# A change to a kernel

A Trainium2 kernel in raw Bass. Each change is traced through the code before it is run; then its result is given, and at the end why.

## The inputs

From the reference program:

~~~python
D_MODEL = 1024
BATCH = 1
SEQ = 1024
DEPTH = 1
N_MEM = 256
Q_BLOCK = 128
RMS_EPS = 1e-6
NEG_INF = -1e30
ROPE_THETA = 10000.0
POS_OFFSET_MAX = 1024
DIFF_HEADS = 8
DIFF_HALF_DIM = 32
DIFF_V_DIM = 2 * DIFF_HALF_DIM
DIFF_QK_WIDTH = DIFF_HEADS * 2 * DIFF_HALF_DIM
DIFF_WIDTH = DIFF_HEADS * DIFF_V_DIM
MLA_HEADS = 8
MLA_Q_RANK = 256
MLA_KV_RANK = 128
MLA_NOPE_DIM = 64
MLA_ROPE_DIM = 32
MLA_QK_DIM = MLA_NOPE_DIM + MLA_ROPE_DIM
MLA_V_DIM = 64
MLA_WIDTH = MLA_HEADS * MLA_V_DIM
MIX_WIDTH = DIFF_WIDTH + MLA_WIDTH
IN_SPLITS = (DIFF_QK_WIDTH,
             2 * DIFF_QK_WIDTH,
             2 * DIFF_QK_WIDTH + DIFF_WIDTH,
             2 * DIFF_QK_WIDTH + DIFF_WIDTH + MLA_Q_RANK,
             2 * DIFF_QK_WIDTH + DIFF_WIDTH + MLA_Q_RANK + MLA_KV_RANK)
IN_PROJ_WIDTH = IN_SPLITS[-1] + MLA_ROPE_DIM
MEM_HEADS = 4
MEM_HEAD_DIM = 128
MEM_WIDTH = MEM_HEADS * MEM_HEAD_DIM
N_GROUPS = 4
EXPERTS_PER_GROUP = 8
N_EXPERTS = N_GROUPS * EXPERTS_PER_GROUP
def setup_inputs(seed=0):
    out = dict(first_inputs(seed))
    for name, value in second_inputs(seed + 1).items():
        if name != "x":
            out[name + "_2"] = value
    return out
def setup_inputs(seed=0):
    import zlib
    import numpy as np
    out = dict(_drawn_inputs(seed))
    spreads = {}
    factors = {'diff_lambda_k2': 7.369,
     'norm_cross_g': 5.804,
     'norm_mem_g': 4.333,
     'b_group_router': 11.488,
     'b_expert_router': 3.342,
     'fox_q_gain_2': 7.179,
     'fox_k_gain_2': 8.0,
     'mlstm_i_bias_2': 200.0,
     'mlstm_h_gain_2': 4.057,
     'swa_q_gain_2': 8.0,
     'swa_k_gain_2': 8.0,
     'swa_sinks_2': 200.0,
     'rel_bias_2': 3.206}
    for name, (base, spread) in spreads.items():
        noise = np.random.default_rng([zlib.crc32(name.encode()), seed]).standard_normal(out[name].shape)
        drawn = base * np.exp(spread * noise) if base else spread * noise
        out[name] = jnp.asarray(drawn.astype(out[name].dtype))
    for name, factor in factors.items():
        out[name] = (out[name] * factor).astype(out[name].dtype)
    return out
~~~

## The kernel

This version passes the check below. Parts that the changes do not touch are left out, as marked.

~~~python
from contextlib import ExitStack
import numpy as np
import concourse.bass as bass
from concourse import mybir
F32 = mybir.dt.float32
F32R = mybir.dt.float32r
I32 = mybir.dt.int32
U32 = mybir.dt.uint32
ALU = mybir.AluOpType
ACT = mybir.ActivationFunctionType
AX = mybir.AxisListType.X
P = 128
S = 1024
D = 1024
ST = S // P
# ... lines 16 to 24 left out
MLA_W = MLA_HEADS * MLA_V
# ... lines 26 to 29 left out
MEM_T, MEM_HEADS, MEM_HD = 256, 4, 128
MEM_W = MEM_HEADS * MEM_HD
# ... lines 32 to 41 left out
HD = 64
C_FQ, C_FF, C_CU, C_MQ, C_MI, C_MO, C_SQ = 0, 768, 772, 1540, 2308, 2316, 2572
# ... lines 44 to 65 left out
        self.sem, self.total, self.start, self.count = sem, 0, 0, 0
# ... lines 67 to 78 left out
class Core:
    def __init__(self, nc, ctx, dram, out, scratch):
        self.nc, self.ctx, self.dram, self.out = nc, ctx, dram, out
        self.scratch = scratch
        self.chains, self.names = {}, {}
        sb = self.sb
        self.banks = [[ctx.enter_context(nc.semaphore(f"bank{n}_{i}")) for i in range(SEMS)] for n in range(2)]
# ... lines 86 to 98 left out
        self.expert_highs = ctx.enter_context(nc.semaphore("expert_up_highs"))
        self.expert_lows = ctx.enter_context(nc.semaphore("expert_up_lows"))
        self.up_weights_in = ctx.enter_context(nc.semaphore("up_weights_in"))
        self.halves_out = [ctx.enter_context(nc.semaphore(f"halves_out_{n}")) for n in ("first", "sums", "second")]
# ... lines 103 to 116 left out
        self.branch_weights_in = [ctx.enter_context(nc.semaphore(f"branch_weights_in{b}")) for b in range(2)]
        self.down_in = ctx.enter_context(nc.semaphore("down_in"))
        self.raw_in = [ctx.enter_context(nc.semaphore(f"expert_weights_in{s}")) for s in range(RAW + RAW_DOWN)]
# ... lines 120 to 125 stand in the diff
        self.ident = sb("ident", [P, P])
        self.ones = sb("ones", [P, P])
        self.ones64 = sb("ones64", [P, P])
# ... lines 129 to 138 left out
    def sb(self, name, shape, dt=F32, ctx=None):
        return (ctx or self.ctx).enter_context(self.nc.sbuf_tensor(self.unused(name), shape, dt))
    def ps(self, name, shape, ctx):
        return ctx.enter_context(self.nc.psum_tensor(self.unused(name), shape, F32))
    def phase(self):
        self.bank, self.taken = 1 - self.bank, 0
        other = [s.num for s in self.banks[1 - self.bank]]
        self.nc.gpsimd.sem_clear(range(min(other), max(other) + 1))
        return ExitStack()
    def sems(self, phase, names):
        n = len(names.split())
        got = self.banks[self.bank][self.taken:self.taken + n]
        assert len(got) == n, phase
        self.taken += n
        return got
# ... lines 154 to 156 left out
    def own(self, engine_name, engine):
# ... lines 158 to 201 left out
    steps(0, per_round, before=False, own=True)
# ... lines 203 to 206 left out
def norm_turn(k, phase, X, tiles, gain, HT, rows_out=None, rows_gain=None, save=None):
    nc = k.nc
    pairs = tiles // 2
    with k.phase() as ctx:
# ... lines 211 to 214 left out
        plain = [tile[:].rearrange("p (c s) -> p c s", s=P) for tile in junk]
        if rows_out is not None:
            row_gain = k.sb(f"{phase}_row_gain", [P, D], ctx=ctx)
            gained = [k.sb(f"{phase}_gained{b}", [P, D], ctx=ctx) for b in range(2)]
            row_gain_in, rows_made = k.sems(phase, "row_gain_in rows_made")
        even_squares, odd_squares, mean_ready, root_ready, rstd_ready, scaled_ready, turns, stored, kept0, kept1, highs, lows0, lows1, passed = k.sems(
# ... lines 221 to 330 left out
        raw = [k.sb(f"{phase}_w{b}", [P, kc, P], ctx=ctx) for b in range(2)]
        paired = isinstance(src, tuple)
        weights = [pair(k, f"{phase}_ws{b}", [P, kc, P], ctx) for b in range(2)] if paired else raw
        stage = [k.sb(f"{phase}_stage{b}", [P, tokens], F32R if low is not None else F32, ctx) for b in range(2)]
        low_stage = [k.sb(f"{phase}_low{b}", [P, tokens], F32R, ctx) for b in range(2)] if low is not None else None
        acc = [k.ps(f"{phase}_acc{b}", [P, max(tokens, HALF)], ctx) for b in range(2)]
# ... lines 337 to 341 left out
        w_in0, w_in1, products, split, passed, evacuated, stored0, stored1, highs = k.sems(
            phase, "w_in0 w_in1 products split passed evacuated stored0 stored1 highs")
        stores = 1 if low is None else 2
        w_in, stored = (w_in0, w_in1), (stored0, stored1)
# ... lines 346 to 348 left out
        def chunks(engine, body, start=0):
# ... lines 350 to 466 left out
def project_tokens(k, phase, loads, n_cols, src, kc, dest, tiles=ST):
# ... lines 468 to 472 left out
        acc = [k.ps(f"{phase}_acc{b}", [P, 2 * HALF], ctx) for b in range(2)]
        w_in, copied, products, evacuated, passed = k.sems(phase, "w_in copied products evacuated passed")
# ... lines 475 to 519 left out
def project_values(k, phase, loads, n_cols, src, places, spare=None):
# ... lines 521 to 526 left out
        raw = spare if spare is not None else k.sb(f"{phase}_w", [P, 2, per, n_cols], ctx=ctx)
        w = pair(k, f"{phase}_ws", [P, KD, n_cols], ctx)
        acc = [k.ps(f"{phase}_acc{b}", [P, count, HALF], ctx) for b in range(2)]
        w_in0, w_in1, w_in2, w_in3, highs, lows, products, evacuated = k.sems(
            phase, "w_in0 w_in1 w_in2 w_in3 highs lows products evacuated")
# ... lines 532 to 573 left out
        raw = [k.sb(f"{phase}_w{b}", [P, kc, P], ctx=ctx) for b in range(2)]
# ... lines 575 to 580 left out
        acc = [k.ps(f"{phase}_acc{b}", [P, S], ctx) for b in range(2)]
        turned = [k.ps(f"{phase}_turned{b}", [P, ST, P], ctx) for b in range(2)]
        w_in0, w_in1, products, split, src_split, passed, evacuated, turns, added = k.sems(
            phase, "w_in0 w_in1 products split src_split passed evacuated turns added")
# ... lines 585 to 659 left out
        raw = [k.sb(f"ft_w{c}", [P, DIFF_W], ctx=ctx) for c in range(RING)]
        w = pair(k, "ft_ws", [P, KD, DIFF_W], ctx)
        junk = k.sb("ft_junk", [P, D], ctx=ctx)
        plain = k.sb("ft_plain", [P, KD, P], ctx=ctx)
# ... lines 664 to 669 left out
        acc = [k.ps(f"ft_acc{b}", [P, DIFF_W], ctx) for b in range(2)]
# ... lines 671 to 900 left out
    N, N_LATENT, KPE, FIRST_DIFF, HEADS_BEHIND = 12, 3, 3, 4, 5
    scale = MLA_QK ** -0.5
    with k.phase() as ctx:
        raw = [k.sb(f"fr_w{b}", [P, KD, P], ctx=ctx) for b in range(2)]
        weights = [pair(k, f"fr_ws{b}", [P, KD, P], ctx) for b in range(2)]
        stage = [k.sb(f"fr_stage{b}", [P, S], F32R, ctx) for b in range(2)]
# ... lines 907 to 917 left out
        norm = k.X[:, 6:8, :]
# ... lines 919 to 923 left out
        acc = [k.ps(f"fr_acc{b}", [P, S], ctx) for b in range(2)]
# ... lines 925 to 932 left out
        w_loaded, stored, q_stored = (w_in0, w_in1), (stored0, stored1), (q_stored0, q_stored1)
# ... lines 934 to 939 left out
        def left(j):
            return (squared, j + 1) if j < N_LATENT else (kpe_made, 3) if j == KPE else (
                (stage_lows, j - FIRST_DIFF + 1) if j < N else (values, 2 * (j - N) + 2))
# ... lines 943 to 1230 left out
        for tiles, col, sources in ((dq[b], 0, (high, high, low)), (dk[b], DIFF_QK, (high, low, high))):
# ... lines 1232 to 1239 left out
    N = DIFF_HEADS * ST
# ... lines 1241 to 1250 left out
        scores = [k.ps(f"twin_scores{n}", [P, S], ctx) for n in range(2)]
# ... lines 1252 to 1254 left out
        products, shifted, diff_exps, latent_exps, weighed, mixed, turns, copied, values, inverted, scaled, first_highs, first_lows, latent_highs, latent_lows = k.sems(
            "twin", "products shifted diff_exps latent_exps weighed mixed turns copied values inverted scaled first_highs first_lows latent_highs latent_lows")
# ... lines 1257 to 1456 left out
        raw = [*(qt[:, n, :] for n in range(4)), scaled[:]]
# ... lines 1458 to 1464 left out
        acc = k.ps("mix_acc", [P, D], ctx)
# ... lines 1466 to 1788 left out
        H = pair(k, "mix_h", [P, KD, S], ctx)
        first_tokens(k, H, vd)
        vm = k.sb("vm", [P, ST, MLA_W], ctx=ctx)
# ... lines 1792 to 1799 left out
        kv, mem, raw = memory_views(memory)
        km = k.sb("mem_k", [P, MEM_HEADS, MEM_T], ctx=ctx)
        vm = k.sb("mem_v", [P, MEM_T // P, MEM_W], ctx=ctx)
# ... lines 1803 to 1814 left out
        scores = k.ps("cross_scores", [P, MEM_HEADS, MEM_T], ctx)
        shared = k.ps("cross_shared", [P, 2 * MEM_HEADS, P], ctx)
        acc = k.ps("cross_acc", [P, D], ctx)
        turned = k.ps("cross_turned", [P, KD, P], ctx)
        head_cols, routed_cols = shared[:, 0:MEM_HEADS, :], shared[:, MEM_HEADS, 0:R]
        keys = [tile[:, 2 * n:2 * n + 2, :].rearrange("p a m -> p (a m)")[:, 0:MEM_T] if tile is scores else
                tile[:, 4 * n:4 * n + 2, :].rearrange("p a m -> p (a m)") for tile in (turned, scores) for n in range(2)]
# ... lines 1822 to 2081 left out
def route(k, logits, slots, weights, spare_rows, slot_of_block, rows, raw, first_up, load_main):
    nc = k.nc
    E, G, EG = EXPERTS, GROUPS, PER_GROUP
    with k.phase() as ctx:
        sb = lambda name, shape, dt=F32: k.sb(f"route_{name}", shape, dt, ctx=ctx)
# ... lines 2087 to 2092 left out
        first = [sb(f"first{c}", [P, ST]) for c in range(2)]
        eq = sb("eq", [P, ST, EG])
        hot_e = [sb(f"hot_e{c}", [P, ST, EG]) for c in range(2)]
        ratio, total = sb("ratio", [P, ST]), sb("total", [P, ST])
# ... lines 2097 to 2107 left out
        lane, own = sb("lane", [P, 1]), sb("own", [P, ST, E])
# ... lines 2109 to 2118 left out
        made, rounded, shifted, exped, hot_made, ranked, blocks_made, tokens_made, lanes_made, tabled, slotted, gathers = k.sems(
            "route", "made rounded shifted exped hot_made ranked blocks_made tokens_made lanes_made tabled slotted gathers")
# ... lines 2121 to 2281 left out
    N = len(SEQUENCE)
# ... lines 2283 to 2299 left out
        stored, up_highs, up_lows = (stored0, stored1), k.expert_highs, k.expert_lows
# ... lines 2301 to 2534 left out
def mixer_ahead(k):
    with ExitStack() as ahead:
        sb = lambda name, shape: k.sb(f"ahead_{name}", shape, ctx=ahead)
        pair(k, "ahead_h", [P, KD, S], ahead)
        sb("up_raw0", [P, 2, KD, P])
        sb("fox_y", [P, 2, S])
        ml_y, swa_y = sb("ml_y", [P, 2, S]), sb("swa_y", [P, 4, S])
        sb("head_gains", [P, 9])
        sb("a_col", [P, ST, 4])
        sb("floor_col", [P, ST, 4])
        sb("v2", [P, ST, 3 * P])
        sb("vm", [P, ST, 4, HD + 1])
        sb("sinks", [P, 8])
        sb("mixer_pad", [P, 8])
        raw = [sb(f"mt_w{b}", [P, 5 * P]) for b in range(1, 4)]
# ... lines 2550 to 2552 left out
    for col, at, n in ((C_FV, 0, 256), (C_SV, 256, 128), (C_MV, 384, 256)):
# ... lines 2554 to 2563 left out
def mixer_rows(k, HT, vm, biases, sinks, spare, raw):
    nc = k.nc
    H, B, W2 = 4, 32, 3 * P
    w_in = k.dram["w_in_2"][0]
    normed, plain, sigmoid = "normed", "plain", "sigmoid"
    chunks = [("gates", None, None, 0)]
    chunks += [(normed, c * P, k.scratch["fox_qk"][c * P:(c + 1) * P, :], c) for c in range(4)]
    chunks += [(normed, C_SQ + c * P, k.scratch["swa_qk"][c * P:(c + 1) * P, :], 4 + c) for c in range(5)]
    chunks += [(plain, C_CU + c * P, k.scratch["plain"][c * P:(c + 1) * P, :], 0) for c in range(10)]
# ... lines 2573 to 2581 stand in the diff
        index = k.sb("wb_index", [B, 1], ctx=ctx)
        rel = k.sb("wb_rel", [B, 8], ctx=ctx)
        hot = k.sb("wb_hot", [B, W2], ctx=ctx)
        bucket = k.sb("wb_bucket", [B, W2], ctx=ctx)
# ... lines 2586 to 2605 stand in the diff
        late_tile, sum_tile = (y.rearrange("p a (b n) -> p (a b) n", n=HALF) for y in (spare[0][:, :, :], spare[2][:, 2:4, :]))
# ... lines 2607 to 2609 left out
        for j in range(P, 2 * P):
# ... lines 2611 to 2613 left out
            else:
                runs.append([j, j + 1, value])
        def left(j):
            return (copied, 3) if j == 0 else (left_normed, j) if j <= N_NORMED else (left_plain, j - N_NORMED)
# ... lines 2618 to 2620 left out
        def _(sp):
            def load(j):
                sp.wait_ge(lows, j - 1)
# ... lines 2624 to 2641 stand in the diff
            def keep_block(m, sums):
                sp.wait_ge(k.block_sums, sums)
                sp.dma_start(kept_blocks[m], sum_tile).then_inc(k.blocks_kept, 16)
            def load_window(heads):
                sp.wait_ge(wb_stored, 16)
                view = k.scratch["window_rows"]
                for h in heads:
                    skewed = bass.AP(view.tensor, view.offset + h * W2, [[1, P], [1, 2 * P]])
                    sp.dma_start(flipped[:, h, :], skewed).then_inc(wb_loaded, 16)
# ... lines 2651 to 2653 left out
            sp.dma_start(sinks[:], k.dram["swa_sinks_2"].broadcast_to([P, 8])).then_inc(wb_loaded, 16)
            for j in range(2, N):
# ... lines 2656 to 2664 left out
                if j == 3:
                    for n in range(2):
                        own_block = HT[n][:, KD // 2:, HALF:].bitcast(F32)
# ... lines 2668 to 2670 left out
            for n in range(2):
                sp.wait_ge(lows, N - 1 + n)
# ... lines 2673 to 2679 stand in the diff
        @block.gpsimd
# ... lines 2681 to 2686 stand in the diff
            pool.wait_ge(wb_made, 3)
            nc.gpsimd.affine_select(out=flip[:], in_=flip[:], compare_op=ALU.not_equal, fill=1.0, base=1 - P,
# ... lines 2689 to 2694 stand in the diff
                pe.wait_ge(squared, m + 1)
                if m:
                    pe.wait_ge(meaned, m)
                for h in range(2):
                    last = nc.tensor.matmul(sums[:, h * HALF:(h + 1) * HALF], k.ones64[:], square[:, h * HALF:(h + 1) * HALF],
# ... lines 2700 to 2706 stand in the diff
                last.then_inc(turned, 1)
            def window_rows():
# ... lines 2709 to 2711 left out
            def turn_window(h):
                pe.wait_ge(wb_made, 4)
                pe.wait_ge(wb_loaded, 16 * 9)
                if h == 0:
                    pe.wait_ge(wb_rows, 3)
                else:
                    pe.wait_ge(upright, h)
                nc.tensor.matmul(window_ps[:], flip[:], flipped[:, 2 * h:2 * h + 2, :], start=True, stop=True).then_inc(wb_turns, 1)
# ... lines 2720 to 2745 left out
        def _(act):
# ... lines 2747 to 2751 left out
            def leave(j):
                kind, _, _, m = chunks[j]
                act.wait_ge(products, j + 1)
                if kind == "gates":
                    for n in range(3):
                        nc.scalar.activation(raws[n], acc[0][32 * n:32 * n + H, :], ACT.Copy).then_inc(copied, 1)
# ... lines 2758 to 2760 left out
                    nc.scalar.activation(square[:], acc[j % 2][:], ACT.Square).then_inc(squared, 1)
# ... lines 2762 to 2768 stand in the diff
                act.wait_ge(meaned, m + 1)
                nc.scalar.activation(norm[:], norm[:], ACT.Ln).then_inc(rooted, 1)
                act.wait_ge(rooted, 2 * m + 1)
                nc.scalar.activation(norm[:], norm[:], ACT.Exp, scale=-0.5).then_inc(rooted, 1)
            def soften(n, step):
                x = raws[2 * n]
                if step == 0:
                    act.wait_ge(absed, n + 1)
                    nc.scalar.activation(logs[n], x, ACT.Abs).then_inc(logged, 1)
                elif step == 1:
                    act.wait_ge(logged, 3 * n + 1)
                    nc.scalar.activation(logs[n], logs[n], ACT.Exp, scale=-1.0).then_inc(logged, 1)
# ... lines 2781 to 2798 left out
        def _(dve):
# ... lines 2800 to 2804 left out
            def mean(j):
                m = chunks[j][3]
                dve.wait_ge(summed, m + 1)
                v.tensor_scalar(norm[:], sums[:], 1.0 / HD, EPS, ALU.mult, ALU.add).then_inc(meaned, 1)
            def normalise(j):
                m = chunks[j][3]
# ... lines 2811 to 2817 stand in the diff
                    dve.wait_ge(bias_in, 48)
                    dve.wait_ge(copied, 3)
                    for n in (0, 2):
                        v.tensor_scalar(raws[n], raws[n], bias[:, n:n + 1], None, ALU.add).then_inc(absed, 1)
                    link(v.tensor_scalar(raws[1], raws[1], bias[:, 1:2], None, ALU.add))
                elif step in (1, 2):
                    n = step - 1
                    dve.wait_ge(logged, 3 * n + 3)
                    dve.wait_ge(cleared, 1)
                    link(v.scalar_tensor_tensor(out=logs[n], in0=raws[2 * n], scalar=0.0, in1=logs[n], op0=ALU.min,
                                                op1=ALU.subtract))
                    ins = v.tensor_tensor_scan(totals[n], ones, logs[n], 0.0, ALU.mult, ALU.add)
# ... lines 2830 to 2845 stand in the diff
                    dve.wait_ge(bucketed, len(runs))
# ... lines 2847 to 2853 left out
                else:
                    h = step - 2
                    dve.wait_ge(wb_turns, h + 1)
# ... lines 2857 to 2911 left out
def swiglu_up(k, hidden, HT, w_next, early, up_first, ready):
    nc = k.nc
    RING, BANKS, LEAD, PART = 8, 8, 6, KD // 2
    GATE1, UPSUM, GATE2, SUM2, SUM4, SUM3, UP2 = range(7)
    with k.phase() as ctx:
        raw = [up_first, k.sb("up_raw1", [P, 2, KD, P], ctx=ctx)]
# ... lines 2918 to 2923 left out
        lo, hi, first, second = slice(0, PART), slice(PART, KD), slice(0, HALF), slice(HALF, S)
        b11, b12, b21, b22 = (k.X[:, c, s] for c, s in ((lo, first), (lo, second), (hi, first), (hi, second)))
        t1, t2, t3, t4 = b11, b22, b12, b21
        stage = [[k.X[:, c, s] for c in range(PART)] for s in (first, second)]
# ... lines 2928 to 2947 left out
        def source(q):
# ... lines 2949 to 3171 left out
        def _(pool):
            pool.wait_ge(w_sums, 4)
            for f in range(1, FFC):
# ... lines 3175 to 3181 left out
                pool.wait_ge(w_sums, 4 * f + 2)
# ... lines 3183 to 3189 stand in the diff
    A11, A12, A21, A22 = range(4)
    A11_B11, S2_T2, A12_B21, S1_T1, S3_T3, S4_B22, A22_T4 = range(7)
    with k.phase() as ctx:
        raw = k.sb("ga_w", [P, 2, KD, P], ctx=ctx)
        weights = [pair(k, f"ga_ws{b}", [P, PART, P], ctx) for b in range(RING)]
# ... lines 3195 to 3200 stand in the diff
        w_rest = k.sb("ga_w_rest", [P, HALF], ctx=ctx)
# ... lines 3202 to 3208 left out
        norm = k.sb("ga_norm", [P, ST], ctx=ctx)
        neg_sinks = k.sb("ga_neg_sinks", [P, 8], ctx=ctx)
        scores = k.ps("ga_scores", [P, S], ctx)
# ... lines 3212 to 3221 left out
        head_in, row_in = (head_in0, head_in1), (row_in0, row_in1)
        quarters_in, sums_made, added, out = k.gate_quarters_in, k.gate_sums, k.gate_adds, k.gates_out
        block = ctx.enter_context(nc.Block())
        plain = k.scratch["plain"]
# ... lines 3226 to 3229 left out
        branch_raw = [vm[:, :, :, :].rearrange("p t h n -> p (t h n)")[:, c * D:(c + 1) * D] for c in range(2)]
        w_flat = swa_y[:, :, :].rearrange("p c s -> p (c s)")
        w, at = [], 0
        for t in range(ST):
            width = S - t * P
            if t in (5, 7):
                first = 0 if t == 5 else 3 * P
                w.append(w_rest[:, first:first + width])
            else:
                w.append(w_flat[:, at:at + width])
# ... lines 3240 to 3249 stand in the diff
            return n % ST + 1 - first(n)
# ... lines 3251 to 3257 stand in the diff
        gate_order = [(m, i) for m in range(PAIRS) for i in (first_four if m < PAIRS - 1 else turning_four)] + [(PAIRS + p, i) for p in range(PAIRS) for i in last_three]
# ... lines 3259 to 3262 left out
        evac_at = {step: q for q, step in enumerate(ends)}
        split_at = {step: q + RING for q, step in enumerate(ends) if q + RING < N_GATE}
# ... lines 3265 to 3321 left out
        def y_evacuated(i):
            kinds = [group[0] for group in y_groups[0:i + 1]]
            gained = kinds.count("lstm")
            return (y_gained, gained) if kinds[-1] == "lstm" else (y_copied, i + 1 - gained)
        conv_load = {66: 0, 77: 1}
        conv_step = {72 + 10 * c + i: (c, i) for c in range(2) for i in range(5)}
        conv_u, conv_out, conv_b = (swa_y[:, c, :] for c in (1, 2, 3))
# ... lines 3329 to 3331 left out
        def _(sp):
            def load_head(g):
# ... lines 3334 to 3358 stand in the diff
                elif h == 1:
                    sp.wait_ge(values, 4 * ST)
                else:
                    sp.wait_ge(exps, (4 + h - 1) * ST)
                sp.dma_start(row[h % 2][:], k.scratch["mlstm_row"][h:h + 1, :].broadcast_to([P, S])).then_inc(row_in[h % 2], 16)
# ... lines 3364 to 3389 left out
            def load_partial(m, i):
                t = tile_for(m, i)
                sp.wait_ge(out[t], stored_before(m, i))
                source = S1_T1 if i == S4_B22 else S2_T2
# ... lines 3394 to 3402 left out
            def load_block(n):
                c, tokens = swaps[n]
                sp.wait_ge(gate_products, TURN - 3 + (0, 1, 3)[n - 2])
                if n < 4:
                    sp.dma_start(HT[1][:, c, tokens].bitcast(F32), kept_blocks[n - 2]).then_inc(k.blocks_in[n - 2], 16)
                else:
                    for h in range(2):
                        sp.dma_start(HT[h][:, c, tokens].bitcast(F32), kept_blocks[2 + h]).then_inc(k.blocks_in[2], 16)
            def load_conv(c):
                if c == 0:
                    sp.wait_ge(values, 8 * ST)
# ... lines 3414 to 3417 left out
# ... lines 3418 to 3429 stand in the diff
# ... lines 3430 to 3436 left out
                if s % ST == 0 and 1 <= s // ST < 15:
# ... lines 3438 to 3445 stand in the diff
# ... lines 3446 to 3449 left out
        def _(pool):
            nc.gpsimd.memset(causal[:], 0.0).then_inc(made, 1)
            nc.gpsimd.memset(before_mask[:], 0.0).then_inc(made, 1)
            pool.wait_ge(made, 2)
            nc.gpsimd.affine_select(out=causal[:, S - P:S], in_=causal[:, S - P:S], compare_op=ALU.is_ge,
                                    fill=NEG, base=0, pattern=[[-1, P]], channel_multiplier=1).then_inc(made, 1)
            nc.gpsimd.affine_select(out=before_mask[:], in_=before_mask[:], compare_op=ALU.is_ge, fill=NEG, base=0,
                                    pattern=[[1, P]], channel_multiplier=-1).then_inc(made, 1)
            def combine(m, into, a, b, op, count):
# ... lines 3459 to 3470 stand in the diff
# ... lines 3471 to 3480 left out
        def _(pe):
# ... lines 3482 to 3499 stand in the diff
# ... lines 3500 to 3502 left out
                for c in range(chunks_of(n)):
# ... lines 3504 to 3569 left out
        def _(act):
# ... lines 3571 to 3579 left out
            def swap_high(part_index):
# ... lines 3581 to 3583 left out
                source = made_parts[part_index] if n < 2 else HT[1][:, c, tokens].bitcast(F32)
# ... lines 3585 to 3658 left out
        def _(dve):
# ... lines 3660 to 3665 left out
            def swap_low(part_index):
                n, c, tokens = swap_parts[part_index]
                dve.wait_ge(k.block_highs, part_index + 1)
                source = made_parts[part_index] if n < 2 else HT[1][:, c, tokens].bitcast(F32)
# ... lines 3670 to 3828 left out
        raw = [spare[:, b, :] for b in range(4)]
# ... lines 3830 to 3837 left out
        chunks = [(n, c) for n, branch in enumerate(branches) for c in range(branch[2])]
# ... lines 3839 to 3946 left out
        gain, raw, first_rows = ahead
# ... lines 3948 to 3950 left out
        grown_rows, plain = spare[0][:, 0, :], spare[0][:, 1, :].rearrange("p (c s) -> p c s", s=P)
# ... lines 3952 to 4176 left out
def merged_residual(k, merged, w, x_rows, gain, H, spare, up_first):
    nc = k.nc
    PART = 4
    with k.phase() as ctx:
# ... lines 4181 to 4195 left out
        def chunks_of(m):
            return slice(m % 2 * PART, (m % 2 + 1) * PART)
# ... lines 4198 to 4357 left out
def second_mixer(k, slots, weights, HT, up_first, ahead):
    nc = k.nc
    w_in = k.dram["w_in_2"][0]
    H = 4
    x_rows = k.scratch["x_rows"].rearrange("(t p) d -> p t d", p=P)
# ... lines 4363 to 4368 stand in the diff
            k.head_gains = k.sb("head_gains", [P, 9], ctx=inner)
# ... lines 4370 to 4375 stand in the diff
            biases = conv_y[:, :, :].rearrange("p c (h n) -> p (c h) n", n=2 * P)
            with ExitStack() as projecting:
# ... lines 4378 to 4384 stand in the diff
        merge_branches(k, [("w_fox_out_2", fox_y, 2, 0), ("w_mlstm_out_2", ml_y, 2, 2), ("w_swa_out_2", swa_y, 4, 3),
                           ("w_conv_out_2", conv_y, 2, 1)], k.X, HT, w_merge, spare[0:4], branch_raw)
        merged_residual(k, k.X, w_merge, x_rows, k.gain("ffn_norm_2"), HT, spare, up_first)
def store(k, view, tile):
    nc = k.nc
    with k.phase() as ctx:
        (stored,) = k.sems("store", "stored")
        block = ctx.enter_context(nc.Block())
        @block.sync
        def _(sp):
            sp.dma_start(view, tile).then_inc(stored, 16)
            sp.wait_ge(stored, 16)
# ... lines 4397 to 4404 left out
def project_down(k, w, hidden_rows, saved, out, spare, early, kept, ready):
# ... lines 4406 to 4415 left out
    with k.phase() as ctx:
# ... lines 4417 to 4420 left out
        total = kept[:, :, :, :].rearrange("p m c n -> p (m c n)").rearrange("p (t n) -> p t n", n=HALF)
# ... lines 4422 to 4542 left out
        def _(dve):
# ... lines 4544 to 4548 left out
            def add_blocks(n, c):
                to, a, b = {S1_T1: (B12, B12, B11), S2_T2: (B12, B22, B12), S3_T3: (B11, B12, B11), A22_T4: (B12, B12, B21)}[n]
# ... lines 4551 to 4609 left out
def dump(k, tile):
    nc = k.nc
    with k.phase() as ctx:
        (stored,) = k.sems("dump", "stored")
        block = ctx.enter_context(nc.Block())
        @block.sync
        def _(sp):
            sp.dma_start(k.out.rearrange("a (t p) d -> p (a t) d", p=P), tile[:, :, :]).then_inc(stored, 16)
            sp.wait_ge(stored, 16)
def program(nc, dram, out):
    with ExitStack() as ctx:
        scratch = {name: nc.dram_tensor(f"scratch_{name}", shape, F32, kind="Internal").ap() for name, shape in (
# ... lines 4622 to 4628 stand in the diff
        slots = [k.sb(f"slots{c}", [P, ST], U32) for c in range(2)]
        weights = k.sb("route_w", [P, 2, ST])
        ahead = mixer_ahead(k)
        with ExitStack() as routing:
# ... lines 4633 to 4635 left out
        H = pair(k, "second_h", [P, KD, S], None)
# ... lines 4637 to 4654 left out
~~~

## The check

Each version is built for the chip and then run in the instruction-level simulator with its race detector on. The run must end, and the outputs must be finite and agree with the reference within bounds. A version can fail by a data race, a semaphore race, a deadlock, NaN or inf, wrong values, a read of memory that it has not written, or a refusal by the build. The simulator fills memory that was never written with NaN and refuses most reads of bytes that still belong to an earlier tile.

## Change 1, to the kernel above

~~~diff
--- before.py
+++ after.py
@@ -120,6 +120,8 @@
         with ExitStack() as overlaid:
             self.sb("x_first_half", [P, ST // 2, D], ctx=overlaid)
             self.down_parts = pair(self, "moe_down_ws", [P, 2 * D], overlaid)
+        with ExitStack() as overlaid:
+            self.x_rounded = [self.sb(f"x_rounded{c}", [P, S], F32R, overlaid) for c in range(ST)]
         self.X = sb("X", [P, ST, D])
         self.x_spilled = ctx.enter_context(nc.semaphore("x_spilled"))
         self.x_reloaded = ctx.enter_context(nc.semaphore("x_reloaded"))
@@ -2573,9 +2575,14 @@
     chunks += [(sigmoid, C_MO + c * P, k.scratch["mo"][c * P:(c + 1) * P, :], 0) for c in range(2)]
     N = len(chunks)
     N_NORMED = 9
+    low_rows = {1 + c: k.scratch["fox_qk_low"][c * P:(c + 1) * P, :] for c in range(4)}
+    low_rows.update({5 + c: k.scratch["swa_qk_low"][c * P:(c + 1) * P, :] for c in range(5)})
+    low_rows.update({16 + c: k.scratch["lstm_qk_low"][c * P:(c + 1) * P, :] for c in range(4)})
+    split_no = {j: n for n, j in enumerate(sorted(low_rows))}
     with k.phase() as ctx:
         weights = [pair(k, f"pr_ws{b}", [P, KD, P], ctx) for b in range(2)]
-        stage = [k.sb(f"pr_stage{b}", [P, S], ctx=ctx) for b in range(2)]
+        stage = [k.sb(f"pr_stage{b}", [P, S], F32R, ctx) for b in range(2)]
+        high_rows = k.sb("pr_high_rows", [P, S], F32R, ctx)
         square = k.sb("pr_square", [P, S], ctx=ctx)
         norm = k.sb("pr_norm", [P, S], ctx=ctx)
         bias = k.sb("pr_bias", [H, 3], ctx=ctx)
@@ -2586,20 +2593,21 @@
         rows = k.sb("wb_rows", [8, W2], ctx=ctx)
         flip = k.sb("wb_flip", [P, P], ctx=ctx)
         flipped = spare[0].rearrange("p c (h n) -> p (c h) n", n=2 * P)
-        raws, logs, ones, a, top, floor, neg = ([k.X[0:H, c, :] for c in range(3)], [k.X[0:H, c, :] for c in (3, 4)],
+        raws, logs, ones, a, top, floor, minus = ([k.X[0:H, c, :] for c in range(3)], [k.X[0:H, c, :] for c in (3, 4)],
                                                 k.X[0:H, 5, :], k.X[0:H, 6, :], k.X[0:H, 7, :],
                                                 spare[1][0:H, 0, :], spare[1][0:H, 1, :])
         totals = [spare[2][0:H, 0, :], spare[2][0:H, 1, :]]
+        total_high, total_low = k.x_rounded[3][0:H, :], k.x_rounded[0][0:H, :]
         acc = [k.ps(f"pr_acc{b}", [P, S], ctx) for b in range(2)]
         sums = k.ps("pr_sums", [P, S], ctx)
         cols = k.ps("pr_cols", [P, 2, ST, H], ctx)
         window_ps = k.ps("pr_window", [P, HALF], ctx)
         (cleared, highs, lows, products, left_normed, left_plain, stored0, stored1, squared, summed, meaned, rooted, bias_in,
          copied, absed, logged, rows_made, turned, row_stored, rel_in, bucketed, wb_made, hot_made, wb_product, wb_rows,
-         wb_stored, wb_loaded, wb_turns, upright) = k.sems(
+         wb_stored, wb_loaded, wb_turns, upright, row_splits, highs_stored) = k.sems(
             "pr", "cleared highs lows products left_normed left_plain stored0 stored1 squared summed meaned rooted bias_in "
             "copied absed logged rows_made turned row_stored rel_in bucketed wb_made hot_made wb_product wb_rows "
-            "wb_stored wb_loaded wb_turns upright")
+            "wb_stored wb_loaded wb_turns upright row_splits highs_stored")
         w_loaded, stored = k.row_weights_in, (stored0, stored1)
         block = ctx.enter_context(nc.Block())
         w_view = w_in.rearrange("(c p) n -> p c n", p=P)
@@ -2624,18 +2632,28 @@
                 col = chunks[j][1]
                 sp.dma_start(raw[j % 2][:, :, :], w_view[:, :, col:col + P]).then_inc(w_loaded[j % 2], 16)
             def store(j):
-                sp.wait_ge(*left(j))
-                sp.dma_start(chunks[j][2], stage[j % 2][:]).then_inc(stored[j % 2], 16)
+                if j in split_no:
+                    sp.wait_ge(row_splits, 2 * split_no[j] + 1)
+                    sp.dma_start(chunks[j][2], high_rows[:].bitcast(F32)).then_inc(highs_stored, 16)
+                    sp.wait_ge(row_splits, 2 * split_no[j] + 2)
+                    sp.dma_start(low_rows[j], stage[j % 2][:].bitcast(F32)).then_inc(stored[j % 2], 16)
+                else:
+                    sp.wait_ge(*left(j))
+                    sp.dma_start(chunks[j][2], stage[j % 2][:].bitcast(F32)).then_inc(stored[j % 2], 16)
             def store_rows():
-                fox_q = k.scratch["fox_q"].rearrange("(h n) s -> h n s", n=2)
-                fox_k = k.scratch["fox_k"].rearrange("(h n) s -> h n s", n=2)
-                sp.wait_ge(cleared, 2)
-                sp.dma_start(fox_q[:, 0, :], ones).then_inc(row_stored, 16)
-                sp.dma_start(fox_k[:, 1, :], ones).then_inc(row_stored, 16)
-                sp.wait_ge(rows_made, 4)
-                sp.dma_start(fox_q[:, 1, :], totals[0]).then_inc(row_stored, 16)
-                sp.dma_start(fox_k[:, 0, :], neg).then_inc(row_stored, 16)
+                fox_q = k.scratch["fox_q"].rearrange("(h n) s -> h n s", n=4)
+                fox_k = k.scratch["fox_k"].rearrange("(h n) s -> h n s", n=4)
+                sp.wait_ge(cleared, 3)
+                for n in range(2):
+                    sp.dma_start(fox_q[:, 2 + n, :], minus).then_inc(row_stored, 16)
+                    sp.dma_start(fox_k[:, n, :], ones).then_inc(row_stored, 16)
+                sp.wait_ge(rows_made, 5)
+                for n, total in enumerate((total_high, total_low)):
+                    sp.dma_start(fox_q[:, n, :], total.bitcast(F32)).then_inc(row_stored, 16)
+                    sp.dma_start(fox_k[:, 2 + n, :], total.bitcast(F32)).then_inc(row_stored, 16)
                 sp.dma_start(k.scratch["mlstm_row"], top).then_inc(row_stored, 16)
+                zeros = k.ones64[0:4, HD:2 * HD].rearrange("p (o n) -> p o n", o=1).broadcast_to([4, S // HD, HD])
+                sp.dma_start(k.scratch["zero_rows"].rearrange("p (o n) -> p o n", n=HD), zeros).then_inc(row_stored, 16)
             def store_window():
                 sp.wait_ge(wb_rows, 3)
                 sp.dma_start(k.scratch["window_rows"], rows[:]).then_inc(wb_stored, 16)
@@ -2673,7 +2691,8 @@
                 sp.dma_start(raw[n][:, :, :], w_view[:, :, C_GATES + n * HALF:C_GATES + n * HALF + P]).then_inc(k.first_gate_in, 16)
             store(N - 2)
             store(N - 1)
-            sp.wait_ge(row_stored, 16 * 5)
+            sp.wait_ge(row_stored, 16 * 10)
+            sp.wait_ge(highs_stored, 16 * len(split_no))
             sp.wait_ge(k.blocks_kept, 64)
             sp.wait_ge(stored0, 16 * len([j for j in range(1, N) if j % 2 == 0]))
             sp.wait_ge(stored1, 16 * len([j for j in range(1, N) if j % 2 == 1]))
@@ -2681,6 +2700,7 @@
         def _(pool):
             nc.gpsimd.memset(ones, 1.0).then_inc(cleared, 1)
             nc.gpsimd.memset(vm[:, :, :, HD:HD + 1], 1.0).then_inc(cleared, 1)
+            nc.gpsimd.memset(minus, -1.0).then_inc(cleared, 1)
             nc.gpsimd.memset(bucket[:], -1.0).then_inc(wb_made, 1)
             nc.gpsimd.iota(index[:], [[0, 1]], 0, 1, allow_small_or_imprecise_dtypes=True).then_inc(wb_made, 1)
             nc.gpsimd.memset(flip[:], 0.0).then_inc(wb_made, 1)
@@ -2689,6 +2709,15 @@
                                     pattern=[[1, P]], channel_multiplier=1).then_inc(wb_made, 1)
             for at, to, value in runs:
                 nc.gpsimd.memset(bucket[:, at:to], float(value)).then_inc(bucketed, 1)
+            for j, n in split_no.items():
+                rows_of_chunk = stage[j % 2]
+                pool.wait_ge(*left(j))
+                if n:
+                    pool.wait_ge(highs_stored, 16 * n)
+                nc.gpsimd.tensor_copy(high_rows[:], rows_of_chunk[:].bitcast(F32)).then_inc(row_splits, 1)
+                pool.wait_ge(row_splits, 2 * n + 1)
+                nc.gpsimd.tensor_tensor(rows_of_chunk[:], rows_of_chunk[:].bitcast(F32), high_rows[:],
+                                        ALU.subtract).then_inc(row_splits, 1)
         @block.tensor
         def _(pe):
             def sum_squares(m):
@@ -2700,7 +2729,7 @@
                                             start=True, stop=True)
                 last.then_inc(summed, 1)
             def turn_gate_rows():
-                pe.wait_ge(rows_made, 5)
+                pe.wait_ge(rows_made, 6)
                 for n, row in enumerate((a, floor)):
                     for t in range(ST):
                         last = nc.tensor.transpose(cols[:, n, t, :], row[:, t * P:(t + 1) * P], k.ident[0:H, 0:H])
@@ -2762,7 +2791,7 @@
                 else:
                     if j >= 3:
                         act.wait_ge(stored[j % 2], 16 * ((j - 1) // 2 if j % 2 else j // 2 - 1))
-                    nc.scalar.activation(stage[j % 2][:], acc[j % 2][:], ACT.Sigmoid if kind == sigmoid else ACT.Copy
+                    nc.scalar.activation(stage[j % 2][:].bitcast(F32), acc[j % 2][:], ACT.Sigmoid if kind == sigmoid else ACT.Copy
                                          ).then_inc(left_plain, 1)
             def roots(j):
                 m = chunks[j][3]
@@ -2811,7 +2840,7 @@
                 dve.wait_ge(rooted, 2 * m + 2)
                 if j >= 3:
                     dve.wait_ge(stored[j % 2], 16 * ((j - 1) // 2 if j % 2 else j // 2 - 1))
-                v.scalar_tensor_tensor(out=stage[j % 2][:], in0=acc[j % 2][:], scalar=k.head_gains[:, m:m + 1], in1=norm[:],
+                v.scalar_tensor_tensor(out=stage[j % 2][:].bitcast(F32), in0=acc[j % 2][:], scalar=k.head_gains[:, m:m + 1], in1=norm[:],
                                        op0=ALU.mult, op1=ALU.mult).then_inc(left_normed, 1)
             def gate_step(step):
                 if step == 0:
@@ -2830,16 +2859,18 @@
                     if n == 0:
                         ins.then_inc(rows_made, 1)
                         dve.wait_ge(rows_made, 1)
-                        v.tensor_scalar(neg, totals[0], -1.0, None, ALU.mult).then_inc(rows_made, 1)
+                        v.tensor_copy(total_high, totals[0]).then_inc(rows_made, 1)
+                        dve.wait_ge(rows_made, 2)
+                        v.tensor_tensor(total_low, totals[0], total_high, ALU.subtract).then_inc(rows_made, 1)
                     else:
                         link(ins)
                 else:
                     link(v.tensor_tensor(a, raws[1], totals[1], ALU.subtract))
                     link(v.tensor_tensor_scan(top, ones, a, 0.0, ALU.mult, ALU.max))
                     v.tensor_tensor(floor, top, totals[1], ALU.add).then_inc(rows_made, 1)
-                    dve.wait_ge(rows_made, 3)
+                    dve.wait_ge(rows_made, 4)
                     v.tensor_scalar(top, top, -1.0, None, ALU.mult).then_inc(rows_made, 1)
-                    dve.wait_ge(rows_made, 4)
+                    dve.wait_ge(rows_made, 5)
                     dve.sem_inc(rows_made, 1)
             def window_step(step):
                 if step == 0:
@@ -3183,7 +3214,7 @@
                 nc.gpsimd.tensor_tensor(sums[2][:, :, :], block_of(f, 1), sums[1][:, :, :], ALU.subtract).then_inc(w_sums, 1)
                 pool.wait_ge(w_lows, turn(7 * (f - 1) + SUM3))
                 nc.gpsimd.tensor_tensor(sums[3][:, :, :], block_of(f, 0), block_of(f, 2), ALU.subtract).then_inc(w_sums, 1)
-def gated_attention(k, HT, v2, vm, biases, sinks, fox_y, ml_y, swa_y, first_gates):
+def gated_attention(k, HT, v2, vm, biases, sinks, fox_y, ml_y, swa_y, first_gates, lower):
     nc = k.nc
     HEADS, N = 4, SLOTS
     PART, PAIRS, RING = KD // 2, 2 * KD, 2
@@ -3195,6 +3226,8 @@
         raw_odd = k.sb("ga_w_odd", [P, 2, PART, P], ctx=ctx)
         stage = [k.sb(f"ga_stage{b}", [P, HALF], ctx=ctx) for b in range(4)]
         probs = [k.sb(f"ga_p{b}", [P, S], ctx=ctx) for b in range(2)]
+        with ExitStack() as overlaid:
+            lower = [*lower, k.sb("ga_lower3", [P, S], F32R, overlaid)]
         row = [k.sb(f"ga_row{b}", [P, S], ctx=ctx) for b in range(2)]
         pt = row[1][:].rearrange("p (c n) -> p c n", n=P)
         causal = row[0]
@@ -3240,10 +3273,14 @@
                 at += width
         def kind_of(n):
             return "fox" if n < 4 * ST else "lstm" if n < 8 * ST else "window"
-        def q_of(n):
-            return k.X[:, 4 + 2 * (n // ST % 2), :]
-        def k_of(n):
-            return k.X[:, 5 + 2 * (n // ST % 2), :]
+        def own_of(g):
+            return k.x_rounded[4 + 2 * (g % 2)]
+        def other_of(g):
+            return k.x_rounded[5 + 2 * (g % 2 if g < 8 else g // 4 - 2)]
+        def other_low_of(g):
+            return lower[g % 2 if g < 8 else 3 if g < 12 else 2]
+        def own_again_of(g):
+            return k.x_rounded[2 + g % 2] if g < 4 else own_of(g)
         def first(n):
             return max(n % ST - 1, 0) if kind_of(n) == "window" else 0
         def chunks_of(n):
@@ -3251,7 +3288,7 @@
         def turned_count(n):
             return n if n <= 4 * ST else 4 * ST if n <= 8 * ST else n - 4 * ST
         def head_target(g):
-            loads = sum(4 if h < 4 else 2 for h in range(g % 2, g + 1, 2))
+            loads = sum(8 if h < 4 else 6 if h < 8 or h % 4 == 0 else 2 for h in range(g % 2, g + 1, 2))
             return 16 * loads
         first_four, last_three = (A11_B11, A12_B21, S2_T2, S1_T1), (A22_T4, S3_T3, S4_B22)
         turning_four = (A11_B11, S2_T2, A12_B21, S1_T1)
@@ -3334,25 +3371,34 @@
                 h, b = g % 4 if g < 8 else g - 8, g % 2
                 if g >= 2:
                     sp.wait_ge(products, ST * (g - 1))
-                q, keys = q_of(g * ST), k_of(g * ST)
+                if g == 8:
+                    sp.wait_ge(exps, 7 * ST)
+                if g == 12:
+                    sp.wait_ge(values, 8 * ST)
+                own, other, other_low, own_again = own_of(g), other_of(g), other_low_of(g), own_again_of(g)
                 if g < 4:
-                    sources = ((q[0:HD, :], k.scratch["fox_qk"][h * HD:(h + 1) * HD, :]),
-                               (q[HD:HD + 2, :], k.scratch["fox_q"][h * 2:h * 2 + 2, :]),
-                               (keys[0:HD, :], k.scratch["fox_qk"][256 + h * HD:256 + (h + 1) * HD, :]),
-                               (keys[HD:HD + 2, :], k.scratch["fox_k"][h * 2:h * 2 + 2, :]))
+                    highs_of, lows_of, own_at, other_at = k.scratch["fox_qk"], k.scratch["fox_qk_low"], h * HD, 256 + h * HD
                 elif g < 8:
-                    at_q, at_k = C_MQ - C_CU + h * HD, C_MQ - C_CU + (HEADS + h) * HD
-                    sources = ((q[0:HD, :], plain[at_q:at_q + HD, :]), (keys[0:HD, :], plain[at_k:at_k + HD, :]))
+                    highs_of, lows_of = plain[C_MQ - C_CU:, :], k.scratch["lstm_qk_low"]
+                    own_at, other_at = (HEADS + h) * HD, h * HD
                 else:
-                    at_k = 512 + h // 4 * HD
-                    sources = ((q[0:HD, :], k.scratch["swa_qk"][h * HD:(h + 1) * HD, :]),
-                               (keys[0:HD, :], k.scratch["swa_qk"][at_k:at_k + HD, :]))
+                    highs_of, lows_of, own_at, other_at = k.scratch["swa_qk"], k.scratch["swa_qk_low"], h * HD, 512 + h // 4 * HD
+                sources = [(own[0:HD, :], highs_of[own_at:own_at + HD, :]), (own[HD:2 * HD, :], lows_of[own_at:own_at + HD, :])]
+                if g < 8 or g % 4 == 0:
+                    sources += [(other[0:HD, :], highs_of[other_at:other_at + HD, :]),
+                                (other[HD:2 * HD, :], highs_of[other_at:other_at + HD, :]),
+                                (other_low[0:HD, :], lows_of[other_at:other_at + HD, :]),
+                                (other_low[HD:HD + 4, :], k.scratch["fox_k"][h * 4:h * 4 + 4, :] if g < 4 else k.scratch["zero_rows"])]
+                if g < 4:
+                    sources += [(own_again[0:HD, :], highs_of[own_at:own_at + HD, :]),
+                                (own_again[HD:HD + 4, :], k.scratch["fox_q"][h * 4:h * 4 + 4, :])]
                 for tile, source in sources:
-                    sp.dma_start(tile, source).then_inc(head_in[b], 16)
-            def load_branches():
+                    sp.dma_start(tile.bitcast(F32), source).then_inc(head_in[b], 16)
+            def load_branch(c):
                 sp.wait_ge(values, 8 * ST)
-                for c in range(2):
-                    sp.dma_start(branch_raw[c], k.dram["w_fox_out_2"][0][c * P:(c + 1) * P, :]).then_inc(k.branch_weights_in[c], 16)
+                if c:
+                    sp.wait_ge(products, N)
+                sp.dma_start(branch_raw[c], k.dram["w_fox_out_2"][0][c * P:(c + 1) * P, :]).then_inc(k.branch_weights_in[c], 16)
             def load_row(h):
                 if h == 0:
                     sp.wait_ge(shifted, 4 * ST)
@@ -3418,12 +3464,11 @@
                 for tile, source in ((conv_u, c), (conv_b, 2 + c), (conv_out, 4 + c)):
                     sp.dma_start(tile, plain[source * P:(source + 1) * P, :]).then_inc(conv_in, 16)
             load_head(0)
-            load_head(1)
-            sp.dma_start(ml_y[:, :, :], k.scratch["mo"].rearrange("(c p) s -> p c s", p=P)).then_inc(mo_in, 16)
             for a in (A11, A22):
                 load_quarter(1, a)
             for q in range(RING):
                 load_quarters(q)
+            load_head(1)
             for s in range(END):
                 if s in row_load:
                     load_row(row_load.index(s))
@@ -3438,8 +3483,13 @@
                     load_head(s // ST + 1)
                 if s in conv_load:
                     load_conv(conv_load[s])
+                if s == 64:
+                    sp.wait_ge(products, 8 * ST)
+                    sp.dma_start(ml_y[:, :, :], k.scratch["mo"].rearrange("(c p) s -> p c s", p=P)).then_inc(mo_in, 16)
                 if s == 70:
-                    load_branches()
+                    load_branch(0)
+                if s == N + 1:
+                    load_branch(1)
                 if s == 88:
                     sp.wait_ge(conv_made, 2)
                     sp.dma_start(k.scratch["conv"][P:2 * P, :], conv_out).then_inc(conv_stored, 16)
@@ -3459,12 +3509,6 @@
                 nc.gpsimd.tensor_tensor(quarter(m, into), quarter(m, a), quarter(m, b), op).then_inc(sums_made, 1)
                 pool.wait_ge(sums_made, sums_of(m, count))
             for m in range(2 * PAIRS):
-                for g in (4, 5):
-                    if m == 2 * g - 2:
-                        pool.wait_ge(products, ST * (g - 1))
-                        for tile in (q_of(g * ST), k_of(g * ST)):
-                            nc.gpsimd.memset(tile[HD:HD + 2, :], 0.0).then_inc(made, 1)
-                        pool.wait_ge(made, 4 + 2 * (g - 3))
                 for a in (A21, A22) if m < PAIRS else (A11, A21):
                     pool.wait_ge(*quarter_in(m, a))
                 if m < PAIRS:
@@ -3482,18 +3526,16 @@
             def score(n):
                 g, t = n // ST, n % ST
                 pe.wait_ge(head_in[g % 2], head_target(g))
-                if n in (4 * ST, 5 * ST):
-                    pe.wait_ge(made, 4 + 2 * (g - 3))
                 if n:
                     pe.wait_ge(shifted, n)
-                if kind_of(n) == "lstm":
-                    width, key, own, other = S - t * P, t * P, k_of(n), q_of(n)
-                else:
-                    width, key, own, other = chunks_of(n) * P, first(n) * P, q_of(n), k_of(n)
+                width, key = (S - t * P, t * P) if kind_of(n) == "lstm" else (chunks_of(n) * P, first(n) * P)
+                own, other, other_low, own_again = own_of(g), other_of(g), other_low_of(g), own_again_of(g)
                 for at in range(0, width, HALF):
                     to = min(at + HALF, width)
-                    last = nc.tensor.matmul(scores[:, at:to], own[0:HD + 2, t * P:(t + 1) * P], other[0:HD + 2, key + at:key + to],
-                                            start=True, stop=True)
+                    nc.tensor.matmul(scores[:, at:to], own[:, t * P:(t + 1) * P], other[:, key + at:key + to],
+                                     start=True, stop=False)
+                    last = nc.tensor.matmul(scores[:, at:to], own_again[0:HD + 4, t * P:(t + 1) * P],
+                                            other_low[0:HD + 4, key + at:key + to], start=False, stop=True)
                 last.then_inc(products, 1)
             def turn_probs(n):
                 pe.wait_ge(exps, n + 1)
@@ -4363,6 +4405,8 @@
     with ExitStack() as ctx:
         fox_y = k.sb("fox_y", [P, 2, S], ctx=ctx)
         conv_y = up_first[:, :, :, :].rearrange("p m c n -> p m (c n)")
+        with ExitStack() as overlaid:
+            lower = [k.sb(f"ga_lower{b}", [P, S], F32R, overlaid) for b in range(2)]
         ml_y = k.sb("ml_y", [P, 2, S], ctx=ctx)
         swa_y = k.sb("swa_y", [P, 4, S], ctx=ctx)
         with ExitStack() as inner:
@@ -4370,6 +4414,9 @@
             k.a_col = k.sb("a_col", [P, ST, H], ctx=inner)
             k.floor_col = k.sb("floor_col", [P, ST, H], ctx=inner)
             v2 = k.sb("v2", [P, ST, 3 * P], ctx=inner)
+            with ExitStack() as overlaid:
+                k.sb("ga_lower_below", [P, S], ctx=overlaid)
+                lower.append(k.sb("ga_lower2", [P, S], F32R, overlaid))
             vm = k.sb("vm", [P, ST, H, HD + 1], ctx=inner)
             sinks = k.sb("sinks", [P, 8], ctx=inner)
             k.sb("mixer_pad", [P, 8], ctx=inner)
@@ -4378,7 +4425,7 @@
                 raw = [k.sb(f"pr_w{b}", [P, KD, P], ctx=projecting) for b in range(2)]
                 mixer_tokens(k, slots, weights, HT, v2, vm, x_rows, (fox_y, conv_y, ml_y, swa_y), ahead, raw)
                 mixer_rows(k, HT, vm, biases, sinks, (fox_y, ml_y, swa_y), raw)
-            gated_attention(k, HT, v2, vm, biases, sinks, fox_y, ml_y, swa_y, raw)
+            gated_attention(k, HT, v2, vm, biases, sinks, fox_y, ml_y, swa_y, raw, lower)
         branch_raw = [vm[:, :, :, :].rearrange("p t h n -> p (t h n)")[:, c * D:(c + 1) * D] for c in range(2)]
         spare = [y[:, c, :] for y, chunks in ((fox_y, 2), (ml_y, 2), (swa_y, 4)) for c in range(chunks)]
         w_merge = k.dram["w_merge_out_2"][0]
@@ -4622,7 +4669,8 @@
             ("qk1", (2 * DIFF_QK, S)), ("qk1_low", (2 * DIFF_QK, S)), ("qm", (MLA_HEADS * MLA_QK, S)), ("km", (MLA_HEADS * NOPE, S)),
             ("kpe", (ROPE, S)), ("ffn_rows", (S, D)),
             ("expert_rows", (N_BLOCKS * BLK, D)), ("fox_qk", (512, S)), ("swa_qk", (640, S)), ("plain", (1280, S)),
-            ("mo", (256, S)), ("fox_q", (8, S)), ("fox_k", (8, S)), ("mlstm_row", (4, S)), ("window_rows", (8, 3 * P)),
+            ("fox_qk_low", (512, S)), ("swa_qk_low", (640, S)), ("lstm_qk_low", (512, S)), ("zero_rows", (4, S)),
+            ("mo", (256, S)), ("fox_q", (16, S)), ("fox_k", (16, S)), ("mlstm_row", (4, S)), ("window_rows", (8, 3 * P)),
             ("x_rows", (S, D)), ("gates", (4 * D, S)), ("conv", (256, S)), ("hidden", (7 * HALF_FF * P, HALF)), ("token_blocks", (4 * P, KD // 2 * HALF)), ("debug", (1280, S)))}
         k = Core(nc, ctx, dram, out, scratch)
         first_mixer(k)
~~~

### Trace

1. Hunks in order.
   - Core: `x_rounded`, eight F32R `[P, S]` tiles laid over `X`.
   - mixer_rows: `low_rows`, `split_no`; F32R `stage`; new `high_rows` (4096 B); `neg` becomes `minus`; `total_high`/`total_low` on X chunks 3 and 0; semaphores `row_splits`, `highs_stored`; new stores; Pool splits; `rows_made` renumbered.
   - gated_attention: `lower` tiles over ml_y, vm and `ga_row0`; operand selectors; load counts; moved `ml_y`, head 1 and branch loads; zero memsets removed; two matmuls per score block.
   - program: low and zero scratch tensors; `fox_q`/`fox_k` grow to 16 rows.

2. Chunk numbers. Gates are j=0, fox 1..4, swa 5..9, plain 10..19, sigmoid 20..21, so N=22. `C_MQ - C_CU` = 768 is six plain chunks, so LSTM q and k are j=16..19. `low_rows` has 13 keys, numbered 0..12. Correct.

3. Can `high_rows` be overwritten early? For j=1, Pool waits left_normed 1, copies (row_splits 1), waits 1, subtracts in place (2). SP stores highs at 1 and lows at 2. For n=1 Pool waits highs_stored 16, so DMA 0 has finished. For n=12 it waits 192. Only one high DMA is ever in flight. The preceding subtract also reads `high_rows` on Pool, and the next copy has no wait on it. The Trainium skill says that a Q7 core starts the next instruction when it finishes its own share, and that core k keeps partitions 16k..16k+15. Reader and overwriter of each partition are therefore the same core, in order. The read-after-write from copy to subtract has its own wait.

4. Can `stage` be overwritten early? The writer for j=3 waits stored1 at 16. That increment now comes from the low store of j=1, which waits the subtract. One `stored` increment per chunk remains, so for j=21 the 16*10 covers 1,3,..,19, and the final waits hold. The highs never leave from `stage`.

5. Could Pool and SP block each other? Pool's earlier work waits only its own wb_made. The split of j waits left(j) and earlier high stores. For a split chunk `store(j)` waits only Pool's split. DVE at j waits stores of j-2. No printed cycle. The full order inside SP's loop is left out, but its tail, `store(N - 2)` then `store(N - 1)`, ascends.

6. The totals. `total_high` lies on logs[0] and `total_low` on raws[0]. The last readers are the scalar_tensor_tensor and the scan for n=0; the former is linked, the latter raises rows_made to 1, and DVE waits 1. Copy gives 2, wait 2, low gives 3, floor 4, top 5, sem_inc 6. `store_rows` at 5 covers both totals and top; PE at 6 covers the end. `minus` is the third `cleared` increment and SP waits 3. `row_stored`: 4+4+1+1 = 10, matching `16 * 10`.

7. The bias rows. fox_q holds (high, low, -1, -1) and fox_k (1, 1, high, low). The product is total_q minus total_k. The zeros come from `ones64[0:4, 64:128]`; its use for 64-wide head sums needs it block diagonal, though its fill is left out. `[4,16,64]` matches the zero_rows view.

8. Space in mixer_rows, in bytes. X 32768, second_h 65536, up_first 8192, fox_y 8192, ml_y 8192, swa_y 16384, v2 12288, vm 8320, raw 8192, three constants 1536, small tiles about 484: 170084. Phase: pr_ws 16384, stage 8192, high_rows 4096, square and norm 8192, hot/bucket/rows 4608, flip 512, bias/index/rel about 80: 42064. Total about 212150. The Trainium skill's 224 less 16 KiB is about 208 KiB; about 212,800 can be used. About 650 bytes remain for gains in left-out lines of Core: tight, not shown to overflow. The value of SEMS is also left out; 28 names become 30.

9. Attention geometry. lower0 and lower1 are allocated after fox_y, 8192 B, exactly under ml_y. lower2 follows v2 plus 4096 B, so it is vm bytes 4096..8191, the same as `branch_raw[1]`. lower3 follows probs, so it is row[0].

10. Who still needs those bytes? lower3 is first loaded for g=8; head 6 is the last user of row[0], and SP waits exps 56, which covers that head. lower2 is first loaded for g=12, after values 64; the existing branch load uses the same point for vm. `load_branch(1)` overwrites lower2 only after products N=128. It runs if END exceeds 129; END is left out, though score slots alone run to 127 with turns and values behind them.

11. Does `ml_y` arrive too late? It is now loaded at s=64 after products 64, when g=7 has finished lower1. If DVE gained an LSTM pair before then, it would wait mo_in and stop `shifted`. The lines that place `y_groups` are left out. The selector stops using lower0/1 exactly at g=8, consistent with gaining after the LSTM scores, but no printed line settles it.

12. Load counts. g=0: 2+4+2 = 8. g=4: 6. g=8 and g=12: 6; other windows: 2. `head_target(8)` = 16*(8+8+6+6+6) = 544, and `head_target(15)` = 16*(8+8+6+6+2*4) = 576. They match the sources lists.

13. Reuse. `load_head(g)` waits products ST*(g-1), through head g-2. own chunks 4/6 alternate; other chunk 5 serves g=8..11 after g=6, and chunk 7 serves 12..15 after g=7. Heads 9..11 reuse keys that PE already waited for at g=8. own_again uses chunks 2/3 only for fox. Other uses of X chunks 0..3 there are left out. The new exps 56 wait stands at s=56, where products 56 was already awaited; head 7 and its row precede it on SP.

14. Matmul content and written bytes. The first has own (high; low) against other (high; high), K=128, all rows loaded. The second has own high against other low, K=68. For g>=4 own_again rows 64..67 hold low values but meet rows of zero; those rows are loaded at g=4..7, 8 and 12. LSTM swaps q and k consistently: own at (HEADS+h)*HD is k, other at h*HD is q. Each block of at most 512 columns opens with start=True and closes with the second matmul on the same columns, one bank. High parts were rounded on the F32R write; loads under bitcast keep the bits.

15. Removed memsets. Their increments were `made` 5..8; the PE waits at 4 + 2*(g-3), i.e. 6 and 8, go with them. The four mask increments remain.

16. No printed line yields a fault. The riskiest access is the lower0/1 use of ml_y, closed for loading by `sp.wait_ge(products, 8 * ST)`; the unseen gain timing and the margin of about 650 bytes are the remaining risks. The forecast is a pass.

Verdict before the run: it passes the check (chance of passing: 68 in 100).

### Result

The version failed with a data race.

~~~text
RaceCondition: Single-core race (core 0)
WRITE(pr_high_rows) without proper synchronization with prior op READ(pr_high_rows) which is Pool instruction #280, but this WRITE is only synchronized with Pool instructions through #279.
Prior Instruction I-15855 :  PL TensorTensor wait:S[bank1_29]>=19 out=[dt.float32r@pr_stage0_set:[[1024, 128], [1, 1024]]] in=[dt.float32@pr_stage0_set:[[1024, 128], [1, 1024]], dt.float32r@pr_high_rows_set:[[1024, 128], [1, 1024]]] op=AluOpType.subtract  update:S[bank1_29]++1
Current Instruction I-15858 :  PL TensorCopy wait:S[bank1_30]>=160 out=[dt.float32r@pr_high_rows_set:[[1024, 128], [1, 1024]]] in=[dt.float32@pr_stage1_set:[[1024, 128], [1, 1024]]]  update:S[bank1_29]++1
~~~

## Trying a fix

Both accesses are on Pool. The prior TensorTensor waits `row_splits` at 19 = 2*9+1, so it is the subtract of split 9 (j=16) and reads `high_rows`. The current TensorCopy waits `highs_stored` at 160 = 16*10, so it is the copy of split 10 (j=17) and overwrites `high_rows`. SP issues the high store of split 9 once the copy has raised `row_splits` to 19, without waiting for the subtract that raises it to 20. The count 160 therefore proves only the copy, and `left(j)` does not name that subtract either. The added split loop set this off; step 3 excused it by core order, which the check does not accept. A wait at 2*n ahead of the overwriting copy supplies the missing order. No other printed new write lacks this.

~~~diff
--- before.py
+++ after.py
@@ -2715,4 +2715,5 @@
                 if n:
                     pool.wait_ge(highs_stored, 16 * n)
+                    pool.wait_ge(row_splits, 2 * n)
                 nc.gpsimd.tensor_copy(high_rows[:], rows_of_chunk[:].bitcast(F32)).then_inc(row_splits, 1)
                 pool.wait_ge(row_splits, 2 * n + 1)
~~~

Before split n, exactly n copies and n subtracts have raised `row_splits`, so 2*n is reached and means that the last subtract has finished reading `high_rows`. The wait depends only on earlier Pool work, so it adds no deadlock, space or count. The remaining risk is a fault that this one hid in attention: the unseen gain timing against the later `ml_y` load, the unseen END, and other users of X chunks 2 and 3. A pass is more likely than not. Chance of passing: 77 in 100.

The patched version passed the check.

The run confirms that the one wait removes the reported race and that no further fault appears in the check; the patched version was not run on a chip. The patch cures the fault as the check defines it. It gives up only the overlap of a copy's start with the tail of the preceding subtract, and keeps the whole change.

## Why change 1 failed

The deciding rule comes from the message: Pool's program order is not taken as order for this overwrite. Before the change there was no `high_rows` and no Pool split, so this pair of accesses did not exist.

On a chip, likely no harm (not run): both operands start at partition 0 and span 128, so one Q7 core does both accesses to any partition, and the Trainium skill's GPSIMD Engine Reference says a core starts its next instruction after finishing its share. The printed lines do not explain why no earlier pair was reported.

The trace in hindsight. Step 3 went wrong. It found the exact pair, "the next copy has no wait on it", and then closed it by per-core order. That argument speaks for the chip; it was assumed, without checking, that the race detector accepts it.

The printed code pointed the other way. On DVE, `v.tensor_tensor(floor, top, totals[1], ALU.add)` reads `top`, and `dve.wait_ge(rows_made, 4)` stands before the in-place rewrite of `top`, a wait of an engine on its own earlier reader. On Pool, `pool.wait_ge(made, 2)` and the new `pool.wait_ge(row_splits, 2 * n + 1)` show self-waits too.

Step 16 inherits the error in "No printed line yields a fault". Step 8 also miscounts: the `pr` list goes from 29 names to 31, not from 28 to 30, and the message's `bank1_29` and `bank1_30` are its last two. This slip did not cause the failure. These sums stand on recount: ten row stores, head targets 544 and 576, about 212150 bytes. The patched version passed with the risks that steps 8 and 11 left open, the space margin and the gain timing, untouched.

To carry over. When a loop on Pool reuses one scratch tile, check that the overwriting instruction is ordered after the tile's last reader on Pool itself, by an explicit drain or by a wait, for instance on the count that this reader raises or on something that itself waited for that count. A wait on a DMA that follows only the earlier copy does not cover that reader for the race detector.
